# A change to a kernel

A Trainium2 kernel in raw Bass. Each change is traced through the code before it is run; then its result is given, and at the end why.

## The inputs

From the reference program:

~~~python
D_MODEL = 1024
BATCH = 1
SEQ = 1024
DEPTH = 1
GRID_W = 64
CTX_LEN = 256
N_MOD = 6
DIFF_HEADS = 4
DIFF_DH = 64
DIFF_VD = 2 * DIFF_DH
ATTN_WIDTH = DIFF_HEADS * DIFF_VD
HY_WIDTH = D_MODEL - ATTN_WIDTH
HY_ORDER = 2
HY_DIRS = 2
HY_EMB_DIM = 33
HY_BANDS = (HY_EMB_DIM - 1) // 2
HY_FILTER_ORDER = 64
HY_DECAY_TARGET = 1e-2
HY_FAST_DECAY_PCT = 0.3
HY_SLOW_DECAY_PCT = 1.5
Q_COLS = DIFF_HEADS * 2 * DIFF_DH
K_COLS = Q_COLS
V_COLS = ATTN_WIDTH
HY_COLS = (HY_ORDER + 1) * HY_WIDTH
IN_COLS = Q_COLS + K_COLS + V_COLS + HY_COLS
MIX_WIDTH = ATTN_WIDTH + HY_WIDTH
D_FF = 2816
SHORT_CONV = 3
ROPE_BASE = 10000.0
QBLOCK = 128
EPS = 1e-6
F32 = jnp.float32
CHUNK = 64
LEFT_CHUNKS = 8
HEAD_DIM = 64
N_HEADS_A = 8
N_HEADS_B = 8
WIDTH_A = N_HEADS_A * HEAD_DIM
WIDTH_B = N_HEADS_B * HEAD_DIM
MAX_REL = 128
N_REL = 2 * MAX_REL + 1
QUERY_BLOCK = 128
CONV_WIDTH = 3
IN_WIDTH = 3 * WIDTH_A + 3 * WIDTH_B + 2 * D_MODEL
_drawn_inputs = setup_inputs
def setup_inputs(seed=0):
    out = dict(first_inputs(seed))
    for name, value in second_inputs(seed + 1).items():
        if name != "x":
            out[name + "_2"] = value
    return out
def setup_inputs(seed=0):
    import zlib
    import numpy as np
    out = dict(_drawn_inputs(seed))
    spreads = {}
    factors = {'b_mod': 3.11,
     'norm_mix': 8.0,
     'norm_ffn': 8.0,
     'lam_q1': 8.0,
     'lam_k1': 8.0,
     'lam_q2': 5.138,
     'lam_k2': 22.221,
     'subln': 8.0,
     'hy_conv_b': 5.324,
     'hy_freq': 8.0,
     'hy_norm': 8.0,
     'ffn_conv_b': 8.0,
     'norm1_g_2': 5.795,
     'q_norm_g_2': 8.0,
     'k_norm_g_2': 8.0,
     'rel_bias_2': 6.343,
     'norm2_g_2': 3.804,
     'ffn_conv_b_2': 7.855}
    for name, (base, spread) in spreads.items():
        noise = np.random.default_rng([zlib.crc32(name.encode()), seed]).standard_normal(out[name].shape)
        drawn = base * np.exp(spread * noise) if base else spread * noise
        out[name] = __import__('jax').numpy.asarray(drawn.astype(out[name].dtype))
    for name, factor in factors.items():
        out[name] = (out[name] * factor).astype(out[name].dtype)
    return out
~~~

## The kernel

This version passes the check below. Parts that the changes do not touch are left out, as marked.

~~~python
from contextlib import ExitStack
import math
import numpy as np
import concourse.bass as bass
from concourse import mybir
F32 = mybir.dt.float32
F32R = mybir.dt.float32r
ALU = mybir.AluOpType
ACT = mybir.ActivationFunctionType
AX = mybir.AxisListType
S, D, C = 1024, 1024, 256
DFF = 2816
NF = DFF // 128
# ... lines 14 to 17 left out
LAM_INIT = 0.8 - 0.6 * math.exp(0.0)
SMALL = [("c", 8), ("c_ctx", 8), ("b_mod", 48), ("norm_mix", 8), ("norm_ffn", 8), ("subln", 1),
         ("hy_conv_w", 36), ("hy_conv_b", 12), ("hy_norm", 4), ("hy_skip", 8),
         ("ffn_conv_w", 3 * NF), ("ffn_conv_b", NF), ("final_norm", 8), ("norm1_g_2", 8),
         ("q_norm_g_2", 1), ("k_norm_g_2", 1), ("norm2_g_2", 8), ("ffn_conv_w_2", 6 * NF),
         ("ffn_conv_b_2", 2 * NF), ("hy_b1", 1), ("hy_b2", 1), ("hy_b3", 1), ("hy_freq", 1),
         ("lam_q1", 1), ("lam_k1", 1), ("lam_q2", 1), ("lam_k2", 1)]
SOFF = {}
_o = 0
for _n, _c in SMALL:
    SOFF[_n] = _o
    _o += _c
NSMALL = _o
SETS = {"wmod": 48, "wqkv": 12, "whyp": 12, "wout": 8, "up": 2 * NF, "down": NF,
        "proj2": 40, "br": 8, "wout2": 8, "up2": 2 * NF, "down2": NF,
# ... lines 33 to 50 stand in the diff
    for i in range(12):
        out.append(("whyp", i))
        one()
    while rest:
        one()
    for _ in range(2):
        out += [("dfwd", i) for i in range(8)] + [("dinv", i) for i in range(8)]
    out += [("wout", i) for i in range(8)]
    def ffn(up, down):
        h = NF // 2
        for fh in range(2):
            for f in range(fh * h, fh * h + h):
                out.append((up, f))
                out.append((up, NF + f))
# ... lines 65 to 71 left out
def build(nc, A, OUT):
    with ExitStack() as ctx:
        _build(nc, A, OUT, ctx)
def _build(nc, A, OUT, ctx):
    def sem(name):
        return ctx.enter_context(nc.semaphore(name))
    class Queue:
# ... lines 79 to 81 left out
        def wait(self, *toks):
            for s, v in flat(toks):
                if self.seen.get(id(s), 0) < v:
                    self.seen[id(s)] = v
                    self.e.wait_ge(s, v)
        def __call__(self, f, *toks, sig=True):
            self.wait(*toks)
            ins = f(self.e)
            self.k = self.k + 1
            if sig:
# ... lines 92 to 94 left out
        def here(self):
            return (self.sem, self.n)
# ... lines 97 to 106 left out
    pool, sp = Queue("pool", nc.gpsimd), Queue("sp", nc.sync)
    dma_n = {}
    dma_s = {}
    def dma(eng, key, dst, src, *toks):
        if key not in dma_s:
            dma_s[key], dma_n[key] = sem("d_" + key), 0
        if dma_n[key]:
            eng.wait((dma_s[key], dma_n[key]))
        eng.wait(*toks)
        dma_n[key] += 16
        eng.e.dma_start(dst, src).then_inc(dma_s[key], 16)
        return (dma_s[key], dma_n[key])
    def fence():
        PH.append((pe.k,act.k,dve.k))
        toks = [q.here() for q in (pe, act, dve, pool) if q.n] + [(dma_s[k], dma_n[k]) for k in dma_s if not k.startswith("raw")]
        for q in (act, dve, pool):
            q.wait(*toks)
    def sbx(stack, name, shape, dt=F32):
        return stack.enter_context(nc.sbuf_tensor(name, shape, dt))
    H = sbx(ctx, "H", [128, 2, 8, 1024], F32R)
    HL = sbx(ctx, "HL", [128, NH, 2, 1024], F32R)
    RAW = sbx(ctx, "RAW", [128, NR, 1024])
    small = sbx(ctx, "small", [128, NSMALL])
    ident = sbx(ctx, "ident", [128, 128])
    ones = sbx(ctx, "ones", [128, 128])
    modx = sbx(ctx, "modx", [128, 48])
    modc = sbx(ctx, "modc", [128, 16])
    gsc = sbx(ctx, "gsc", [128, 40])
    lamb = sbx(ctx, "lamb", [128, 8])
    PS = ctx.enter_context(nc.psum_tensor("PS", [128, 8, 512], F32))
    def scr(name, shape):
        return nc.dram_tensor(name, shape, F32, kind="Internal").ap()
    d_K = scr("scr_K", [16, 128, 1024])
    d_q = scr("scr_q", [4, 128, 1024])
    d_k = scr("scr_k", [4, 128, 1280])
    d_v = scr("scr_v", [10, 128, 512])
# ... lines 143 to 147 left out
    def sm(name, i=0, p=128):
        return small[0:p, SOFF[name] + i:SOFF[name] + i + 1]
    t_small = [dma(sp, "c0", small[:, :], A["small"][:, :]), dma(sp, "c1", ident[:, :], A["ident"][:, :])]
    t_ones = dve(lambda e: e.memset(ones[:, :], 1.0))
    sched = schedule()
    class Stream:
# ... lines 154 to 160 left out
        def pump(self):
            while self.nd < len(sched) and (self.nd < NR or self.raw_free[self.nd - NR] is not None):
                j = self.nd
                name, k = sched[j]
                src = A["w_" + name][k]
                self.load[j] = dma(sp, f"raw{j % NR}", RAW[:, j % NR, :], src, self.raw_free[j - NR] if j >= NR else None)
                self.nd += 1
            while self.ns < len(sched) and self.ns <= self.i + LA and self.ns < self.nd:
                j = self.ns
                if sched[j][0] == "wmod":
                    self.ns += 1
                    continue
                m = self.nsplit
                if m >= NH and (m - NH >= len(self.hl_free)):
                    break
                w = self.hl_free[m - NH] if m >= NH else None
                r, h = RAW[:, j % NR, :], HL[:, m % NH]
                t1 = act(lambda e, r=r, h=h: e.activation(h[:, 0, :], r, ACT.Copy), self.load[j], w)
                t2 = dve(lambda e, r=r, h=h: e.tensor_tensor(h[:, 1, :], r, h[:, 0, :].bitcast(F32), ALU.subtract),
                         self.load[j], w, t1)
                self.split[j] = [t1, t2]
                self.hl_slot[j] = m % NH
                self.raw_free[j] = [t1, t2]
                self.nsplit += 1
                self.ns += 1
                while self.nd < len(sched) and (self.nd < NR or self.raw_free[self.nd - NR] is not None):
                    q = self.nd
                    name, k = sched[q]
                    self.load[q] = dma(sp, f"raw{q % NR}", RAW[:, q % NR, :], A["w_" + name][k],
                                       self.raw_free[q - NR] if q >= NR else None)
                    self.nd += 1
        def take(self, name, k):
            assert sched[self.i] == (name, k), (sched[self.i], name, k)
            self.pump()
            j = self.i
            if name == "wmod":
                assert j in self.load
                return RAW[:, j % NR, :], self.load[j]
            return HL[:, self.hl_slot[j]], self.split[j]
        def done(self, tok):
            j = self.i
            if sched[j][0] == "wmod":
                self.raw_free[j] = [tok]
            else:
                self.hl_free.append([tok])
            self.i += 1
            self.pump()
    W = Stream()
    def mm(out, l, r, start, stop, toks=(), sig=False, grp=False):
        pe.k += (l.dtype == F32)
        return pe(lambda e: e.matmul(out, l, r, start=start, stop=stop, skip_group_check=grp), toks, sig=sig)
    def tr(out, x, toks=(), sig=False):
        return pe(lambda e: e.transpose(out, x, ident[:, :]), toks, sig=sig)
    bank = [None] * 8
    def mm3(out, lh, ll, rh, rl, first, last, toks=(), sig=False):
        mm(out, lh, rh, first, False, toks)
        mm(out, lh, rl, False, False)
        return mm(out, ll, rh, False, last, sig=sig)
    pair = [0]
    npair = [4]
    def next_pair():
        p = pair[0] % npair[0]
        pair[0] += 1
        return 2 * p
    def gemm_unit(unit, utok, rhs_h, rhs_l, rtok, nk=8, halves=2, width=512, koff=0):
        b = next_pair()
        for h in range(halves):
            o = PS[:, b + h, 0:width]
            for k in range(nk):
                w = slice((koff + k) * 128, (koff + k + 1) * 128)
                t = mm3(o, unit[:, 0, w], unit[:, 1, w], rhs_h(k, h), rhs_l(k, h), k == 0, k == nk - 1,
                        [utok, rtok[k], bank[b + h]], sig=(k == nk - 1))
        return b, t
    def Hh(k, h):
        return H[:, 0, k, h * 512:(h + 1) * 512]
    def Hl(k, h):
        return H[:, 1, k, h * 512:(h + 1) * 512]
    def two(b):
        return PS[:, b:b + 2, :].rearrange("p a n -> p (a n)")
    def split_to(hi, lo, src, toks, free=None):
# ... lines 241 to 330 stand in the diff
    cc = small[:, SOFF["c"]:SOFF["c"] + 16]
    t1 = act(lambda e: e.activation(sg[:, :], cc, ACT.Silu), t_small)
    tcs = [dve(lambda e, i=i: e.tensor_copy(csl[:, :, i], sg[:, 8 * i:8 * i + 8]), t1) for i in range(2)]
    tl = [dve(lambda e, i=i: e.tensor_tensor(lt[:, i:i + 1], sm(f"lam_q{i + 1}", 0, 64), sm(f"lam_k{i + 1}", 0, 64), ALU.mult), t_small) for i in range(2)]
    t = mm(PS[:, 6, 0:2], ones[0:64, :], lt[:, :], True, True, [tl, t_ones, bank[6]], sig=True)
    t = act(lambda e: e.activation(lamb[:, 0:2], PS[:, 6, 0:2], ACT.Exp), t)
    bank[6] = t
    t = dve(lambda e: e.tensor_tensor(lamb[:, 2:3], lamb[:, 1:2], lamb[:, 0:1], ALU.subtract), t)
    t_lam = dve(lambda e: e.tensor_scalar(lamb[:, 3:4], lamb[:, 2:3], LAM_INIT, None, ALU.subtract), t)
    t_sub = dve(lambda e: e.tensor_scalar(lamb[:, 4:5], sm("subln"), 1.0 - LAM_INIT, None, ALU.mult), t_small)
    def mod_unit(j):
        u, ut = W.take("wmod", j)
        for k in range(8):
            t = mm(PS[:, 7, 2 * j:2 * j + 2], u[:, k * 128:(k + 1) * 128], csl[:, k, :], k == 0, k == 7,
# ... lines 345 to 361 stand in the diff
            w = min(512, width - h)
            t = mm(PS[:, b + h // 512, 0:w], ones[:, :], acc[:, h:h + w], True, True, [toks, t_ones, bank[b + h // 512]], sig=True)
        src = two(b)[:, 0:width]
        t = dve(lambda e: e.tensor_scalar(R[:, 0:width], src, scale, EPS, ALU.mult, ALU.add), t)
# ... lines 366 to 371 stand in the diff
    v_ = sbx(heads, "v1", [128, 2, 10, 128])
    free_head = [None, None]
    tld = {}
    def load_head(h, *toks):
        s = h % 2
        w = [free_head[s], toks]
        tld[h] = [dma(pool, f"hq{s}", q_[0:64, s, 0, :], d_q[h][0:64], w), dma(pool, f"hr{s}", q_[64:128, s, 1, :], d_q[h][64:128], w),
                  dma(pool, f"hk{s}", k_[:, s, :], d_k[h], w),
                  dma(pool, f"hv{s}", v_[:, s], d_v[:, :, h * 128:(h + 1) * 128].rearrange("t p n -> p t n"), w), t_qz]
    with ExitStack() as g:
# ... lines 382 to 423 stand in the diff
            i = evn[0] % 6
            evn[0] += 1
            return i
        rest = list(range(16, 48))
        def one_mod():
            if rest:
                return mod_unit(rest.pop(0))
        def values(hsrc_h, hsrc_l, htok, ntile, name, first, dst, more):
            for u_ in range(4):
                u, ut = W.take(name, first + u_)
                for i in range(ntile):
                    for k in range(2):
                        kt = 2 * u_ + k
                        w = slice(k * 512, (k + 1) * 512)
                        t = mm3(PS[:, i, :], hsrc_h(kt, i), hsrc_l(kt, i), u[:, 0, w], u[:, 1, w], kt == 0, kt == 7,
                                [ut, htok[kt], bank[i]], sig=(k == 1))
                W.done(t)
                if more:
                    more()
            for i in range(ntile):
                s = evs()
                if i % 2:
                    te = act(lambda e, s=s, i=i: e.activation(ev[:, s, 0:512], PS[:, i, :], ACT.Copy), t, evf[s])
                else:
# ... lines 448 to 455 stand in the diff
            if upto > a:
                t = dve(lambda e, a=a: e.tensor_tensor(modx[:, a:upto], mv[:, 0, a:upto], small[:, b0 + a:b0 + upto], ALU.add), pe.here())
# ... lines 458 to 467 stand in the diff
            bank[b] = bank[b + 1] = traw
            def later():
                tt = None
                tp = pool(lambda e: e.tensor_tensor(ev[:, s2, :], ev[:, s, :], rope[:, 0, :], ALU.mult), traw, evf[s2], trp)
                for h in range(2):
                    sl = slice(h * 512, (h + 1) * 512)
                    t = mm(PS[:, 6, :], perm[:, :], ev[:, s, sl], True, True, [traw, trp, bank[6]], sig=True)
                    tt = dve(lambda e, sl=sl: e.tensor_tensor(ev[:, s, sl], PS[:, 6, :], rope[:, 1, sl], ALU.mult), t, tp, trp)
                    bank[6] = tt
                tt = dve(lambda e: e.tensor_tensor(ev[:, s, :], ev[:, s, :], ev[:, s2, :], ALU.add), tt, tp)
                evf[s2] = tt
                evf[s] = dma(pool, f"ev{s}", dst, ev[:, s, :], tt)
            return later
        later = None
        for n in range(8):
            u, ut = W.take("wqkv", n)
            b, tg = gemm_unit(u, ut, Hh, Hl, t_Hx)
            if n >= 4:
                bc = next_pair()
                for k in range(8):
                    w = slice(k * 128, (k + 1) * 128)
                    tgc = mm3(PS[:, bc, 0:256], u[:, 0, w], u[:, 1, w], Hc[:, 0, k, :], Hc[:, 1, k, :], k == 0, k == 7,
                              [t_Hc[k], bank[bc]], sig=(k == 7))
                W.done(tgc)
            else:
                W.done(tg)
# ... lines 494 to 496 left out
            if n >= 4:
                s = evs()
                te = dve(lambda e, s=s, bc=bc: e.tensor_copy(ev[:, s, 0:256], PS[:, bc, 0:256]), tgc, evf[s])
                bank[bc] = bank[bc + 1] = te
                evf[s] = dma(pool, f"ev{s}", d_k[n - 4][:, 0:256], ev[:, s, 0:256], te)
            one_mod()
        later()
        stored = [(dma_s[k], dma_n[k]) for k in dma_s if k[:2] == "ev"]
        load_head(0, stored)
        load_head(1, stored)
        cb, cw = SOFF["hy_conv_b"], SOFF["hy_conv_w"]
        for n in range(12):
            u, ut = W.take("whyp", n)
            b, tg = gemm_unit(u, ut, Hh, Hl, t_Hx)
            W.done(tg)
            s = evs()
            p = two(b)
            o = ev[:, s, :]
            w = [small[:, cw + 12 * i + n:cw + 12 * i + n + 1] for i in range(3)]
            t = act(lambda e, o=o, p=p, w=w, n=n: e.activation(o, p, ACT.Identity, bias=small[:, cb + n:cb + n + 1], scale=w[1]), tg, evf[s])
# ... lines 517 to 519 left out
            evf[s] = dma(pool, f"ev{s}", d_hy[n], o, t)
            one_mod()
        while rest:
            one_mod()
        t = flush_mod(48)
        nf = SOFF["norm_ffn"]
        t_mod2 = dve(lambda e: e.scalar_tensor_tensor(gsc[:, 16:24], modx[:, 32:40], 1.0, small[:, nf:nf + 8], ALU.add, ALU.mult), t)
        npair[0] = 4
        fence()
    ring = [0]
    def next_of(first):
        b = first + ring[0] % 2
        ring[0] += 1
# ... lines 533 to 541 stand in the diff
        t_E, t_Wt, tr_Wt = [[None, None], [None, None]], [None, None], [None, None]
        t_max = [None, None]
        t_exp = [[None, None], [None, None]]
        CH = [(0, 512), (512, 1024), (1024, 1280)]
        def scores(j, m):
            h, t = jobs[j]
            s, sj = h % 2, j % 2
            for c, (a, b) in enumerate(CH):
                tm = mm(PS[:, 3 * m + c, 0:b - a], q_[:, s, m, t * 128:(t + 1) * 128], k_[:, s, a:b], True, True,
                        [tld[h], bank[3 * m + c]], sig=(c == 2))
            pp = PS[:, 3 * m:3 * m + 3, :].rearrange("p a n -> p (a n)")[:, 0:1280]
            x = dve(lambda e: e.tensor_reduce(st[:, sj, m:m + 1], pp, AX.X, ALU.max), tm)
            t_max[m] = dve(lambda e: e.tensor_scalar(st[:, sj, 2 + m:3 + m], st[:, sj, m:m + 1], -0.125, None, ALU.mult), x)
        def exponents(j, m):
            sj = j % 2
            pp = PS[:, 3 * m:3 * m + 3, :].rearrange("p a n -> p (a n)")[:, 0:1280]
            x = act(lambda e: e.activation(E[:, sj, m, :], pp, ACT.Exp, bias=st[:, sj, 2 + m:3 + m], scale=0.125,
# ... lines 559 to 562 left out
        def combine(j):
            sj = j % 2
            x = dve(lambda e: e.reciprocal(st[:, sj, 6:8], st[:, sj, 4:6]), t_exp[sj])
            x1 = dve(lambda e: e.tensor_tensor(st[:, sj, 8:9], st[:, sj, 7:8], lamb[:, 3:4], ALU.mult), x, t_lam)
            x2 = dve(lambda e: e.tensor_scalar(Wt[:, sj, :], E[:, sj, 0, :], st[:, sj, 6:7], None, ALU.mult), x, tr_Wt[sj])
            x3 = dve(lambda e: e.scalar_tensor_tensor(Wt[:, sj, :], E[:, sj, 1, :], st[:, sj, 8:9], Wt[:, sj, :], ALU.mult, ALU.add), x1, x2)
            t_E[sj] = [x2, x3]
            t_Wt[sj] = x3
        t_WT, t_pv = [], [None]
        def turn(j, c):
# ... lines 573 to 576 left out
            for q in range(nb):
                kb = 4 * c + q
                tm = tr(PS[:, b, q * 128:(q + 1) * 128], Wt[:, sj, kb * 128:(kb + 1) * 128], [t_Wt[sj], bank[b]], sig=(q == nb - 1))
            dst = WT[:, 4 * c:4 * c + nb, i * 128:(i + 1) * 128]
            src = PS[:, b, 0:nb * 128].rearrange("p (k n) -> p k n", k=nb)
            x = act(lambda e: e.activation(dst, src, ACT.Copy), tm, t_pv[0])
            bank[b] = x
            t_WT.append(x)
            tr_Wt[sj] = tm
        t_ao = []
        done = {}
        def values_of(j):
# ... lines 589 to 591 left out
            for kb in range(10):
                tm = mm(PS[:, b, :], v_[:, s, kb, :], WT[:, kb, :], kb == 0, kb == 9, [t_WT, bank[b]], sig=(kb == 9))
# ... lines 594 to 596 left out
            x = dve(lambda e: e.tensor_copy(O[:, o, :], PS[:, b, :]), tm, done.get(j - 8))
            bank[b] = x
            y = act(lambda e: e.activation(sq[:, o, :], O[:, o, :], ACT.Square), x)
            done[j] = y
            if t == 7:
                free_head[s] = tm
                if h + 2 < 4:
                    load_head(h + 2)
        def norm_of(j):
# ... lines 606 to 608 left out
            x = mm(PS[:, b, :], ones[:, :], sq[:, o, :], True, True, [done[j], bank[b]], sig=True)
# ... lines 610 to 613 left out
            x = dve(lambda e: e.scalar_tensor_tensor(O[:, o, :], O[:, o, :], lamb[:, 4:5], sq[:, o, :], ALU.mult, ALU.mult), x, t_sub)
            sl = slice((t // 4) * 512, (t // 4 + 1) * 512)
            r = split_to(H[:, 0, h, sl], H[:, 1, h, sl], O[:, o, :], x)
            done[j] = r
            t_ao.append(r)
# ... lines 619 to 621 left out
        for j in range(35):
# ... lines 623 to 627 left out
                values_of(j - 2)
            if 0 < j < 33:
                turn(j - 1, 0)
            if j + 1 < 32:
                exponents(j + 1, 0)
                scores(j + 1, 1)
            if 0 < j < 33:
                turn(j - 1, 1)
                turn(j - 1, 2)
            if j + 1 < 32:
                exponents(j + 1, 1)
            if j % 4 == 2 and j > 4:
# ... lines 640 to 645 stand in the diff
        kt_ = sbx(g, "kt", [128, 2, 1024])
        tp_ = sbx(g, "tp", [128, 2, 1024])
        t_z = [dma(sp, f"z{c}", z[:, c, :], d_hy[c], act.here(), dve.here(), pool.here(), pe.here(), t_ao, [(dma_s[k], dma_n[k]) for k in ("ev0", "ev1", "ev2", "ev3", "ev4", "ev5")]) for c in range(4)]
        tpf, ktf = [None, None], [None, None]
        t_PM = None
        for o in range(2):
            for c in range(4):
                s = c % 2
                x1 = dve(lambda e, s=s, c=c: e.tensor_tensor(tp_[:, s, 0:512], z[:, c, 0:512], z[:, c, 1023:511:-1], ALU.add), t_z[c], tpf[s])
                x2 = dve(lambda e, s=s, c=c: e.tensor_tensor(tp_[:, s, 512:1024], z[:, c, 0:512], z[:, c, 1023:511:-1], ALU.subtract), t_z[c], tpf[s])
                for b in range(8):
                    tm = tr(PS[:, b, c * 128:(c + 1) * 128], tp_[:, s, b * 128:(b + 1) * 128], [x1, x2, bank[b]], sig=(b == 7))
                tpf[s] = tm
            t_P = []
            for st_ in range(4):
                for pm in range(2):
                    b = 4 * pm + st_
                    sl = slice(pm * 512, (pm + 1) * 512)
                    t1 = act(lambda e, b=b, sl=sl, st_=st_: e.activation(H[:, 0, 4 + st_, sl], PS[:, b, :], ACT.Copy), tm, t_PM)
                    t2 = dve(lambda e, b=b, sl=sl, st_=st_: e.tensor_tensor(H[:, 1, 4 + st_, sl], PS[:, b, :], H[:, 0, 4 + st_, sl].bitcast(F32), ALU.subtract), t1, t_PM)
                    bank[b] = t2
                    t_P.append([t1, t2])
            t_QR = []
            for ft in range(8):
                s = ft % 2
                tk = dma(pool, f"kt{s}", kt_[:, s, :], d_K[8 * o + ft], ktf[s])
                u, ut = W.take("dfwd", ft)
                b = 2 * (ft % 2)
                for pm in range(2):
                    for k in range(4):
                        w = slice(pm * 512 + k * 128, pm * 512 + (k + 1) * 128)
                        sl = slice(pm * 512, (pm + 1) * 512)
                        t = mm3(PS[:, b + pm, :], u[:, 0, w], u[:, 1, w], H[:, 0, 4 + k, sl], H[:, 1, 4 + k, sl], k == 0, k == 3,
                                [ut, t_P, bank[b + pm]], sig=(k == 3))
                W.done(t)
                U, V = PS[:, b, :], PS[:, b + 1, :]
                Kr, Ki = kt_[:, s, 0:512], kt_[:, s, 512:1024]
                a, c_ = tp_[:, s, 0:512], tp_[:, s, 512:1024]
                x1 = dve(lambda e, a=a, U=U, Kr=Kr: e.tensor_tensor(a, U, Kr, ALU.mult), t, tk, tpf[s])
                x2 = dve(lambda e, c_=c_, V=V, Kr=Kr: e.tensor_tensor(c_, V, Kr, ALU.mult), t, tk, tpf[s])
                x3 = dve(lambda e, Kr=Kr, V=V, Ki=Ki: e.tensor_tensor(Kr, V, Ki, ALU.mult), x1, x2)
# ... lines 687 to 694 left out
            for ft in range(8):
                u, ut = W.take("dinv", ft)
# ... lines 697 to 706 left out
            for c in range(4):
                s = c % 2
                tk = dma(pool, f"kt{s}", kt_[:, s, :], d_hy[4 + 4 * o + c], ktf[s])
# ... lines 710 to 712 left out
                x1 = dve(lambda e, z1=z1, a=a, sk=sk: e.scalar_tensor_tensor(z1, z1, sk, a, ALU.mult, ALU.add), t_z[c])
                x2 = dve(lambda e, z2=z2, a=a, sk=sk: e.scalar_tensor_tensor(z2, z2, sk, a, ALU.mult, ALU.add), t_z[c])
# ... lines 715 to 720 left out
        ta = None
        for c in range(4):
            if c == 0:
                ta = act(lambda e: e.activation(tp_[:, 0, :], z[:, 0, :], ACT.Square), t_z[0], tpf)
            else:
                t = act(lambda e, c=c: e.activation(tp_[:, 1, :], z[:, c, :], ACT.Square), t_z[c], tpf, ta)
                ta = dve(lambda e: e.tensor_tensor(tp_[:, 0, :], tp_[:, 0, :], tp_[:, 1, :], ALU.add), t, ta)
        tr_ = stat(kt_[:, 0, :], 0, tp_[:, 0, :], [ta, ktf], 4, 1024, 1.0 / 512)
        t_hy = []
        for c in range(4):
            gn = sm("hy_norm", c)
            x = dve(lambda e, c=c, gn=gn: e.scalar_tensor_tensor(z[:, c, :], z[:, c, :], gn, kt_[:, 0, :], ALU.mult, ALU.mult), tr_)
            t_hy.append(split_to(H[:, 0, 4 + c, :], H[:, 1, 4 + c, :], z[:, c, :], x, t_PM))
        t_H = [t_ao[2 * i:2 * i + 2] for i in range(4)] + t_hy
        fence()
    def out_proj(g, X, acc, tmp, xsrc, gate, units, t_H, key):
        ta = None
        tx = []
        fr = [None, None]
        fq = [None, None]
        t_in = {}
        for n in range(8):
            s = n % 2
            t_in[n] = dma(pool, f"{key}{s}", tmp[:, s, :], xsrc[n], fr[s])
            u, ut = W.take(units, n)
# ... lines 746 to 753 left out
            if n == 0:
                ta = act(lambda e: e.activation(acc[:, :], X[:, 0, :], ACT.Square), x)
            else:
                y = act(lambda e, n=n, s=s: e.activation(tmp[:, s, :], X[:, n, :], ACT.Square), x)
                ta = dve(lambda e, s=s: e.tensor_tensor(acc[:, :], acc[:, :], tmp[:, s, :], ALU.add), y, ta)
# ... lines 759 to 761 left out
    def to_H(X, R, tr_, tmp, gcol, shcol, hfree, toks=None):
        out = []
        fr = [None, None]
# ... lines 765 to 786 left out
        ta = None
        tx = []
# ... lines 789 to 870 left out
        X = sbx(g, "X1", [128, 8, 1024])
        acc = sbx(g, "acc1", [128, 1024])
# ... lines 873 to 903 left out
    q_ = sbx(heads, "q2", [128, 2, 2, 1024])
    k_ = sbx(heads, "k2", [128, 2, 1024])
# ... lines 906 to 917 left out
        ev = sbx(g, "ev2", [128, 6, 1024])
# ... lines 919 to 929 left out
        npair[0] = 3
# ... lines 931 to 996 left out
        npair[0] = 4
        fence()
    with ExitStack() as g:
        B = sbx(g, "B2", [128, 8, 640])
        NS = 5
        E = sbx(g, "E2", [128, NS, 1025])
        Sc = B[:, :, :].rearrange("p h n -> p (h n)").rearrange("p (s n) -> p s n", s=NS)
        bias_read = [None]
        WT = sbx(g, "WT2", [128, 8, 512])
# ... lines 1006 to 1010 left out
        t_H = [[], []]
# ... lines 1012 to 1156 left out
        hfree = pe.here()
        t_H = [split_to(H[:, 0, i, :], H[:, 1, i, :], mixed[:, i, :], tmx[i], hfree) for i in range(8)]
        fence()
    with ExitStack() as g:
        X = sbx(g, "X2", [128, 8, 1024])
        acc = sbx(g, "acc2", [128, 1024])
# ... lines 1163 to 1169 left out
        with ExitStack() as g2:
            tx, _ = ffn(g2, X, t_H, "up2", "down2", True, None, acc, True)
            sp.wait(tx)
# ... lines 1173 to 1175 left out
    K = {}
# ... lines 1177 to 1182 left out
    tok = np.arange(1024)
# ... lines 1184 to 1206 left out
    dl = np.abs(np.linspace(mn, mx, 2048, dtype=f32))
# ... lines 1208 to 1212 left out
    fr = np.arange(512)
# ... lines 1214 to 1227 left out
    for ft in range(8):
# ... lines 1229 to 1284 left out
    A, feed = {}, {}
    for n, a in arrays.items():
        A[n] = nc.dram_tensor(f"in_{n}", a.shape, mybir.dt.from_np(a.dtype), kind="ExternalInput").ap()
# ... lines 1288 to 1294 left out
~~~

## The check

Each version is built for the chip and then run in the instruction-level simulator with its race detector on. The run must end, and the outputs must be finite and agree with the reference within bounds. A version can fail by a data race, a semaphore race, a deadlock, NaN or inf, wrong values, a read of memory that it has not written, or a refusal by the build. The simulator fills memory that was never written with NaN and refuses most reads of bytes that still belong to an earlier tile.

## Change 1, to the kernel above

~~~diff
--- before.py
+++ after.py
@@ -33,18 +33,23 @@
         "fcos": 4, "fsin": 4, "dfwd": 8, "dinv": 8}
 def schedule():
     out = []
+    first = [("wmod", j) for j in range(16)]
+    out += first[:4]
+    first = first[4:]
     for _ in range(2):
-        out += [("fcos", i) for i in range(4)] + [("fsin", i) for i in range(4)]
-    out += [("wmod", j) for j in range(16)]
+        for f in [("fcos", i) for i in range(4)] + [("fsin", i) for i in range(4)]:
+            out.append(f)
+            if first:
+                out.append(first.pop(0))
     rest = [("wmod", j) for j in range(16, 48)]
     def one():
         if rest:
             out.append(rest.pop(0))
     for i in range(8, 12):
         out.append(("wqkv", i))
-        one()
     for i in range(8, 12):
         out.append(("wqkv", i))
+        one()
     for i in range(8):
         out.append(("wqkv", i))
         one()
@@ -241,90 +246,6 @@
         t1 = act(lambda e: e.activation(hi, src, ACT.Copy), toks, free)
         t2 = dve(lambda e: e.tensor_tensor(lo, src, hi.bitcast(F32), ALU.subtract), toks, free, t1)
         return [t1, t2]
-    with ExitStack() as g:
-        w4 = sbx(g, "w4", [64, 2048])
-        dl = sbx(g, "dl", [128, 2048])
-        zf = sbx(g, "zf", [33, 1024])
-        w1 = sbx(g, "w1", [33, 64])
-        w23 = sbx(g, "w23", [64, 128])
-        fcol = sbx(g, "fcol", [128, 16])
-        ha = [sbx(g, f"ha{i}", [64, 1024]) for i in range(4)]
-        win = sbx(g, "win", [128, 2, 1024])
-        hw = sbx(g, "hw", [128, 2, 1024])
-        eo = sbx(g, "eo", [128, 2, 1024])
-        ks = sbx(g, "ks", [128, 2, 512])
-        ko = sbx(g, "ko", [128, 4, 1024])
-        tc = [dma(sp, "c2", w4[:, :], A["hy_w4"][:, :]), dma(sp, "c3", dl[:, :], A["deltas"][:, :]),
-              dma(sp, "c4", zf[:, :], A["zf"][:, :]), dma(sp, "c5", w1[:, :], A["hy_w1"][:, :]),
-              dma(sp, "c6", w23[:, 0:64], A["hy_w2"][:, :]), dma(sp, "c7", w23[:, 64:128], A["hy_w3"][:, :]),
-              dma(sp, "c8", fcol[:, :], A["fcol"][:, :])]
-        MAG = 12582912.0
-        C1, C2 = 6.28125, 2 * math.pi - 6.28125
-        PIF = 3.1415925
-        cur, ct = zf, tc
-        for layer in range(3):
-            lhs = (w1[:, :], w23[:, 0:64], w23[:, 64:128])[layer]
-            K = 33 if layer == 0 else 64
-            for h in range(2):
-                tm = mm(PS[0:64, h, :], lhs, cur[0:K, h * 512:(h + 1) * 512], True, True, [ct, tc, bank[h]], sig=True)
-            pp = PS[0:64, 0:2, :].rearrange("p a n -> p (a n)")
-            a0, a1, a2 = ha[0], ha[1], ha[2 + layer % 2]
-            t = dve(lambda e, pp=pp, layer=layer: e.tensor_scalar(a0[:, :], pp, sm(f"hy_b{layer + 1}", 0, 64), sm("hy_freq", 0, 64), ALU.add, ALU.mult), tm, t_small)
-            bank[0] = bank[1] = t
-            t = dve(lambda e: e.tensor_scalar(a1[:, :], a0[:, :], 1.0 / (2 * math.pi), MAG, ALU.mult, ALU.add), t)
-            t = dve(lambda e: e.tensor_scalar(a1[:, :], a1[:, :], MAG, None, ALU.subtract), t)
-            t = dve(lambda e: e.scalar_tensor_tensor(a0[:, :], a1[:, :], -C1, a0[:, :], ALU.mult, ALU.add), t)
-            t = dve(lambda e: e.scalar_tensor_tensor(a0[:, :], a1[:, :], -C2, a0[:, :], ALU.mult, ALU.add), t)
-            t = dve(lambda e: e.tensor_scalar(a0[:, :], a0[:, :], PIF, -PIF, ALU.min, ALU.max), t)
-            ct = act(lambda e, a2=a2: e.activation(a2[:, :], a0[:, :], ACT.Sin), t)
-            cur = a2
-        h3, t_h3 = cur, ct
-        t_win, t_eo, t_hw = [None] * 2, [None] * 2, [None] * 2
-        t_ko = [None] * 4
-        t_used = None
-        for o in range(2):
-            t_H = []
-            for mt in range(8):
-                b = 4 + 2 * (mt % 2)
-                s = mt % 2
-                tw = act(lambda e, s=s, o=o, mt=mt: e.activation(win[:, s, :], dl[:, o * 1024:(o + 1) * 1024], ACT.Exp,
-                                                                scale=fcol[:, mt:mt + 1]), tc, t_hw[s])
-                for c in range(2):
-                    tm = mm(PS[:, b + c, :], h3[:, mt * 128:(mt + 1) * 128], w4[:, (2 * o + c) * 512:(2 * o + c + 1) * 512],
-                            True, True, [t_h3, tc, bank[b + c]], sig=True)
-                th = dve(lambda e, b=b, s=s: e.tensor_tensor(hw[:, s, :], two(b), win[:, s, :], ALU.mult), tm, tw, t_eo[s])
-                bank[b] = bank[b + 1] = th
-                t_hw[s] = th
-                te = dve(lambda e, s=s, mt=mt: e.scalar_tensor_tensor(eo[:, s, 0:512], hw[:, s, 512:1024], fcol[:, 8 + mt:9 + mt],
-                                                                    hw[:, s, 0:512], ALU.mult, ALU.add), th, t_H[mt - 2] if mt >= 2 else None, t_used)
-                tp = pool(lambda e, s=s: e.tensor_tensor(eo[:, s, 512:1024], hw[:, s, 0:512], hw[:, s, 512:1024], ALU.subtract),
-                          th, t_H[mt - 2] if mt >= 2 else None, t_used)
-                t_eo[s] = [te, tp]
-                t_H.append(split_to(H[:, 0, mt, :], H[:, 1, mt, :], eo[:, s, :], [te, tp], t_used))
-            for part in range(2):
-                for ft in range(4):
-                    u, ut = W.take(("fcos", "fsin")[part], ft)
-                    b = 2 * (ft % 2)
-                    off = part * 512
-                    for par in range(2):
-                        for k in range(4):
-                            kk = 4 * par + k
-                            w = slice(kk * 128, (kk + 1) * 128)
-                            t = mm3(PS[:, b + par, :], u[:, 0, w], u[:, 1, w], H[:, 0, kk, off:off + 512], H[:, 1, kk, off:off + 512],
-                                    k == 0, k == 3, [ut, t_H[kk], bank[b + par]], sig=(k == 3))
-                    W.done(t)
-                    s = ft % 2
-                    ti = ft % 2 * 2
-                    tk = act(lambda e, s=s, b=b: e.activation(ks[:, s, :], PS[:, b + 1, :], ACT.Copy), t)
-                    bank[b + 1] = tk
-                    x1 = dve(lambda e, s=s, b=b, ti=ti: e.tensor_tensor(ko[:, ti, 0:512], PS[:, b, :], ks[:, s, :], ALU.add), t, tk, t_ko[ti])
-                    x2 = dve(lambda e, s=s, b=b, ti=ti: e.tensor_tensor(ko[:, ti + 1, 0:512], PS[:, b, :], ks[:, s, :], ALU.subtract), t, tk, t_ko[ti + 1])
-                    bank[b] = x2
-                    act.wait(x2)
-                    t_ko[ti] = dma(pool, f"ko{ti}", d_K[8 * o + ft][:, off:off + 512], ko[:, ti, 0:512], x1)
-                    t_ko[ti + 1] = dma(pool, f"ko{ti + 1}", d_K[8 * o + 4 + ft][:, off:off + 512], ko[:, ti + 1, 0:512], x2)
-            t_used = pe.here()
-        fence()
     csl = sbx(ctx, "csl", [128, 8, 2])
     sg = sbx(ctx, "sgc", [128, 16])
     lt = sbx(ctx, "lt", [64, 2])
@@ -345,17 +266,6 @@
                    [ut, tcs, bank[7]], sig=(k == 7))
         W.done(t)
         return t
-    for j in range(16):
-        t = mod_unit(j)
-    b0 = SOFF["b_mod"]
-    mv = PS[:, 7, 0:96].rearrange("p (j c) -> p c j", c=2)
-    tx = dve(lambda e: e.tensor_tensor(modx[:, 0:16], mv[:, 0, 0:16], small[:, b0:b0 + 16], ALU.add), t, t_small)
-    tc_ = dve(lambda e: e.tensor_tensor(modc[:, 0:16], mv[:, 1, 0:16], small[:, b0:b0 + 16], ALU.add), t, t_small)
-    n0 = SOFF["norm_mix"]
-    nm = small[:, n0:n0 + 8]
-    t_gx = dve(lambda e: e.scalar_tensor_tensor(gsc[:, 0:8], modx[:, 8:16], 1.0, nm, ALU.add, ALU.mult), tx)
-    t_gc = dve(lambda e: e.scalar_tensor_tensor(gsc[:, 8:16], modc[:, 8:16], 1.0, nm, ALU.add, ALU.mult), tc_)
-    t_mod = [t_gx, t_gc, tx, tc_]
     def stat(R, b, acc, toks, n, width=1024, scale=1.0 / 1024):
         t = None
         for h in range(0, width, 512):
@@ -366,6 +276,142 @@
         bank[b] = bank[b + 1] = t
         t = act(lambda e: e.activation(R[:, 0:width], R[:, 0:width], ACT.Sqrt), t)
         return dve(lambda e: e.reciprocal(R[:, 0:width], R[:, 0:width]), t)
+    xs_ = ctx.enter_context(ExitStack())
+    X = sbx(xs_, "Xp", [128, 8, 1024])
+    Rx = sbx(xs_, "Rx", [128, 1024])
+    Rc = sbx(xs_, "Rc", [128, 256])
+    npair[0] = 3
+    with ExitStack() as g:
+        w4 = sbx(g, "w4", [64, 2048])
+        dl = sbx(g, "dl", [128, 2048])
+        zf = sbx(g, "zf", [33, 1024])
+        w1 = sbx(g, "w1", [33, 64])
+        w23 = sbx(g, "w23", [64, 128])
+        fcol = sbx(g, "fcol", [128, 16])
+        h3 = sbx(g, "h3", [64, 1024])
+        win = sbx(g, "win", [128, 2, 1024])
+        hw = sbx(g, "hw", [128, 2, 1024])
+        eo = sbx(g, "eo", [128, 2, 1024])
+        ks = sbx(g, "ks", [128, 2, 512])
+        ko = sbx(g, "ko", [128, 4, 512])
+        ha = [win[0:64, 0], win[0:64, 1], h3, hw[0:64, 0]]
+        xc = ko[:, :, :].rearrange("p a n -> p (a n)").rearrange("p (k n) -> p k n", k=8)
+        tc = [dma(sp, "c2", w4[:, :], A["hy_w4"][:, :]), dma(sp, "c3", dl[:, :], A["deltas"][:, :]),
+              dma(sp, "c4", zf[:, :], A["zf"][:, :]), dma(sp, "c5", w1[:, :], A["hy_w1"][:, :]),
+              dma(sp, "c6", w23[:, 0:64], A["hy_w2"][:, :]), dma(sp, "c7", w23[:, 64:128], A["hy_w3"][:, :]),
+              dma(sp, "c8", fcol[:, :], A["fcol"][:, :])]
+        W.pump()
+        txc = dma(sp, "xc", xc, A["ctxT"].rearrange("k p n -> p k n"))
+        txl = [dma(sp, f"x{i}", X[:, i, :], A["xT"][i]) for i in range(8)]
+        for j in range(2):
+            mod_unit(j)
+        sums = {}
+        def squares(i0, i1):
+            for i in range(i0, i1):
+                tiles = [(xc[:, j, :], Rc[:, :], 256, j) for j in range(2 * i, 2 * i + 2)] if i < 4 else []
+                for x, acc, w, j in [] if i >= 4 else tiles:
+                    add_square(x, acc, w, j, txc)
+                add_square(X[:, i, :], Rx[:, :], 1024, i, txl[i])
+        nsq = [0]
+        sq_free = [None, None]
+        def add_square(x, acc, w, i, tok):
+            if i == 0:
+                sums[w] = act(lambda e: e.activation(acc, x, ACT.Square), tok)
+                return
+            q = nsq[0] % 2
+            nsq[0] += 1
+            o = eo[:, q, 0:w]
+            t = act(lambda e: e.activation(o, x, ACT.Square), tok, sq_free[q])
+            sums[w] = sq_free[q] = pool(lambda e: e.tensor_tensor(acc, acc, o, ALU.add), t, sums[w])
+        MAG = 12582912.0
+        C1, C2 = 6.28125, 2 * math.pi - 6.28125
+        PIF = 3.1415925
+        cur, ct = zf, tc
+        for layer in range(3):
+            lhs = (w1[:, :], w23[:, 0:64], w23[:, 64:128])[layer]
+            K = 33 if layer == 0 else 64
+            b = next_pair()
+            for h in range(2):
+                tm = mm(PS[0:64, b + h, :], lhs, cur[0:K, h * 512:(h + 1) * 512], True, True, [ct, tc, bank[b + h]], sig=True)
+            pp = PS[0:64, b:b + 2, :].rearrange("p a n -> p (a n)")
+            a0, a1, a2 = ha[0], ha[1], ha[2 + layer % 2]
+            if layer:
+                mod_unit(1 + layer)
+            t = dve(lambda e, pp=pp, layer=layer: e.tensor_scalar(a0[:, :], pp, sm(f"hy_b{layer + 1}", 0, 64), sm("hy_freq", 0, 64), ALU.add, ALU.mult), tm, t_small)
+            bank[b] = bank[b + 1] = t
+            t = dve(lambda e: e.tensor_scalar(a1[:, :], a0[:, :], 1.0 / (2 * math.pi), MAG, ALU.mult, ALU.add), t)
+            t = dve(lambda e: e.tensor_scalar(a1[:, :], a1[:, :], MAG, None, ALU.subtract), t)
+            t = dve(lambda e: e.scalar_tensor_tensor(a0[:, :], a1[:, :], -C1, a0[:, :], ALU.mult, ALU.add), t)
+            t = dve(lambda e: e.scalar_tensor_tensor(a0[:, :], a1[:, :], -C2, a0[:, :], ALU.mult, ALU.add), t)
+            t = dve(lambda e: e.tensor_scalar(a0[:, :], a0[:, :], PIF, -PIF, ALU.min, ALU.max), t)
+            squares((0, 2, 5)[layer], (2, 5, 8)[layer])
+            ct = act(lambda e, a2=a2: e.activation(a2[:, :], a0[:, :], ACT.Sin), t)
+            cur = a2
+        t_h3 = ct
+        t_sq = [sums[1024], sums[256]]
+        t_win, t_eo, t_hw = [None] * 2, [None] * 2, [None] * 2
+        t_ko = [None] * 4
+        t_used = t_sq
+        nf_ = 4
+        for o in range(2):
+            t_H = []
+            for mt in range(8):
+                b = next_pair()
+                s = mt % 2
+                tw = act(lambda e, s=s, o=o, mt=mt: e.activation(win[:, s, :], dl[:, o * 1024:(o + 1) * 1024], ACT.Exp,
+                                                                scale=fcol[:, mt:mt + 1]), tc, t_hw[s])
+                for c in range(2):
+                    tm = mm(PS[:, b + c, :], h3[:, mt * 128:(mt + 1) * 128], w4[:, (2 * o + c) * 512:(2 * o + c + 1) * 512],
+                            True, True, [t_h3, tc, bank[b + c]], sig=True)
+                th = dve(lambda e, b=b, s=s: e.tensor_tensor(hw[:, s, :], two(b), win[:, s, :], ALU.mult), tm, tw, t_eo[s])
+                bank[b] = bank[b + 1] = th
+                t_hw[s] = th
+                te = dve(lambda e, s=s, mt=mt: e.scalar_tensor_tensor(eo[:, s, 0:512], hw[:, s, 512:1024], fcol[:, 8 + mt:9 + mt],
+                                                                    hw[:, s, 0:512], ALU.mult, ALU.add), th, t_H[mt - 2] if mt >= 2 else None, t_used)
+                tp = pool(lambda e, s=s: e.tensor_tensor(eo[:, s, 512:1024], hw[:, s, 0:512], hw[:, s, 512:1024], ALU.subtract),
+                          th, t_H[mt - 2] if mt >= 2 else None, t_used)
+                t_eo[s] = [te, tp]
+                t_H.append(split_to(H[:, 0, mt, :], H[:, 1, mt, :], eo[:, s, :], [te, tp], t_used))
+            if o == 0:
+                t_rx = stat(Rx, next_pair(), Rx, sums[1024], 8)
+                t_rc = stat(Rc, next_pair(), Rc, sums[256], 8, 256)
+            for part in range(2):
+                for ft in range(4):
+                    u, ut = W.take(("fcos", "fsin")[part], ft)
+                    b = next_pair()
+                    off = part * 512
+                    for par in range(2):
+                        for k in range(4):
+                            kk = 4 * par + k
+                            w = slice(kk * 128, (kk + 1) * 128)
+                            t = mm3(PS[:, b + par, :], u[:, 0, w], u[:, 1, w], H[:, 0, kk, off:off + 512], H[:, 1, kk, off:off + 512],
+                                    k == 0, k == 3, [ut, t_H[kk], bank[b + par]], sig=(k == 3))
+                    W.done(t)
+                    if nf_ < 16:
+                        t_last = mod_unit(nf_)
+                        nf_ += 1
+                    s = ft % 2
+                    ti = ft % 2 * 2
+                    tk = act(lambda e, s=s, b=b: e.activation(ks[:, s, :], PS[:, b + 1, :], ACT.Copy), t)
+                    bank[b + 1] = tk
+                    x1 = dve(lambda e, s=s, b=b, ti=ti: e.tensor_tensor(ko[:, ti, 0:512], PS[:, b, :], ks[:, s, :], ALU.add), t, tk, t_ko[ti])
+                    x2 = dve(lambda e, s=s, b=b, ti=ti: e.tensor_tensor(ko[:, ti + 1, 0:512], PS[:, b, :], ks[:, s, :], ALU.subtract), t, tk, t_ko[ti + 1])
+                    bank[b] = x2
+                    act.wait(x2)
+                    t_ko[ti] = dma(pool, f"ko{ti}", d_K[8 * o + ft][:, off:off + 512], ko[:, ti, 0:512], x1)
+                    t_ko[ti + 1] = dma(pool, f"ko{ti + 1}", d_K[8 * o + 4 + ft][:, off:off + 512], ko[:, ti + 1, 0:512], x2)
+            t_used = pe.here()
+        fence()
+    t = t_last
+    b0 = SOFF["b_mod"]
+    mv = PS[:, 7, 0:96].rearrange("p (j c) -> p c j", c=2)
+    tx = dve(lambda e: e.tensor_tensor(modx[:, 0:16], mv[:, 0, 0:16], small[:, b0:b0 + 16], ALU.add), t, t_small)
+    tc_ = dve(lambda e: e.tensor_tensor(modc[:, 0:16], mv[:, 1, 0:16], small[:, b0:b0 + 16], ALU.add), t, t_small)
+    n0 = SOFF["norm_mix"]
+    nm = small[:, n0:n0 + 8]
+    t_gx = dve(lambda e: e.scalar_tensor_tensor(gsc[:, 0:8], modx[:, 8:16], 1.0, nm, ALU.add, ALU.mult), tx)
+    t_gc = dve(lambda e: e.scalar_tensor_tensor(gsc[:, 8:16], modc[:, 8:16], 1.0, nm, ALU.add, ALU.mult), tc_)
+    t_mod = [t_gx, t_gc, tx, tc_]
     heads = ctx.enter_context(ExitStack())
     q_ = sbx(heads, "q1", [128, 2, 2, 1024])
     k_ = sbx(heads, "k1", [128, 2, 1280])
@@ -382,42 +428,26 @@
         Hc = sbx(g, "Hc", [128, 2, 8, 256], F32R)
         rope = sbx(g, "rope", [128, 2, 1024])
         perm = sbx(g, "perm", [128, 128])
-        gn = g.enter_context(ExitStack())
-        X = sbx(gn, "Xp", [128, 8, 1024])
-        xc = sbx(gn, "xc", [128, 8, 256])
-        ev, acc, R = q_[:, 0], q_[:, 1, 0, :], q_[:, 1, 1, :]
-        txl = [dma(sp, f"x{i}", X[:, i, :], A["xT"][i], act.here(), dve.here(), pool.here(), pe.here(), t_ko) for i in range(8)]
-        txc = dma(sp, "xc", xc[:, :, :], A["ctxT"].rearrange("k p n -> p k n"))
+        xc = k_[:, :, :].rearrange("p a n -> p (a n)")[:, 0:2048].rearrange("p (k n) -> p k n", k=8)
+        txc = dma(sp, "xc", xc, A["ctxT"].rearrange("k p n -> p k n"), act.here(), dve.here(), pool.here(), pe.here(), t_ko)
         trp = [dma(sp, "c9", rope[:, :, :], A["rope"][:, :, :]), dma(sp, "c10", perm[:, :], A["perm"][:, :])]
-        def norm_in(src, toks, n, width, gcol, shcol, Hd, hfree):
-            ta = None
-            fr = [None] * 2
+        def norm_in(src, toks, R, width, gcol, shcol, Hd, hfree):
             xs, gs, sh = ([f(i) for i in range(8)] for f in (src, gcol, shcol))
-            for i in range(8):
-                s, x = ev[:, i % 2, 0:width], xs[i]
-                if i == 0:
-                    ta = act(lambda e: e.activation(acc[:, 0:width], x, ACT.Square), toks[i], dve.here(), pe.here())
-                else:
-                    t = act(lambda e: e.activation(s, x, ACT.Square), toks[i], fr[i % 2])
-                    ta = dve(lambda e: e.tensor_tensor(acc[:, 0:width], acc[:, 0:width], s, ALU.add), t, ta)
-                    fr[i % 2] = ta
-            tr_ = stat(R, 4, acc, ta, n, width)
             out = []
             for i in range(8):
                 x, g_, h_, hi, lo = xs[i], gs[i], sh[i], Hd(0, i), Hd(1, i)
-                t = dve(lambda e: e.scalar_tensor_tensor(x, x, g_, R[:, 0:width], ALU.mult, ALU.mult), tr_, t_mod)
+                t = dve(lambda e: e.scalar_tensor_tensor(x, x, g_, R[:, 0:width], ALU.mult, ALU.mult), toks[i], t_rx, t_rc, t_mod)
                 t1 = act(lambda e: e.activation(hi, x, ACT.Identity, bias=h_), t, hfree)
                 t2 = dve(lambda e: e.scalar_tensor_tensor(lo, x, h_, hi.bitcast(F32), ALU.add, ALU.subtract), t1, hfree)
                 out.append([t1, t2])
             return out
-        t_Hc = norm_in(lambda i: xc[:, i, :], [txc] * 8, 8, 256, lambda i: gsc[:, 8 + i:9 + i], lambda i: modc[:, i:i + 1],
+        t_Hx = norm_in(lambda i: X[:, i, :], txl, Rx, 1024, lambda i: gsc[:, i:i + 1], lambda i: modx[:, i:i + 1],
+                       lambda h, i: H[:, h, i, :], None)
+        t_Hc = norm_in(lambda i: xc[:, i, :], [txc] * 8, Rc, 256, lambda i: gsc[:, 8 + i:9 + i], lambda i: modc[:, i:i + 1],
                        lambda h, i: Hc[:, h, i, :], None)
-        t_Hx = norm_in(lambda i: X[:, i, :], txl, 8, 1024, lambda i: gsc[:, i:i + 1], lambda i: modx[:, i:i + 1],
-                       lambda h, i: H[:, h, i, :], None)
         fence()
-        gn.close()
         t_qz = [dve(lambda e: e.memset(q_[64:128, :, 0, :], 0.0)), dve(lambda e: e.memset(q_[0:64, :, 1, :], 0.0))]
-        ev = sbx(g, "evp", [128, 6, 1024])
+        ev = X[:, 0:6]
         evf = [None] * 6
         evn = [0]
         def evs():
@@ -448,8 +478,6 @@
                     te = dve(lambda e, s=s, i=i: e.tensor_copy(ev[:, s, 0:512], PS[:, i, :]), t, evf[s])
                 bank[i] = te
                 evf[s] = dma(pool, f"ev{s}", dst(i), ev[:, s, 0:512], te)
-        values(lambda k, i: Hc[:, 0, k, i * 128:(i + 1) * 128], lambda k, i: Hc[:, 1, k, i * 128:(i + 1) * 128],
-               t_Hc, 2, "wqkv", 8, lambda i: d_v[i], one_mod)
         mods_done = [16]
         def flush_mod(upto):
             a = mods_done[0]
@@ -458,10 +486,10 @@
                 mods_done[0] = upto
                 bank[7] = t
                 return t
-        flush_mod(20)
         values(lambda k, i: H[:, 0, k, i * 128:(i + 1) * 128], lambda k, i: H[:, 1, k, i * 128:(i + 1) * 128],
                t_Hx, 8, "wqkv", 8, lambda i: d_v[2 + i], None)
-        npair[0] = 3
+        values(lambda k, i: Hc[:, 0, k, i * 128:(i + 1) * 128], lambda k, i: Hc[:, 1, k, i * 128:(i + 1) * 128],
+               t_Hc, 2, "wqkv", 8, lambda i: d_v[i], one_mod)
         def rope_job(b, tg, dst):
             s, s2 = evs(), evs()
             traw = act(lambda e: e.activation(ev[:, s, :], two(b), ACT.Copy), tg, evf[s])
@@ -533,9 +561,10 @@
         return b
     with ExitStack() as g:
         E = sbx(g, "E1", [128, 2, 2, 1280])
-        Wt = sbx(g, "Wt1", [128, 2, 1280])
-        WT = sbx(g, "WT1", [128, 10, 512])
-        O = sbx(g, "O1", [128, 2, 512])
+        xf = X[:, :, :].rearrange("p k n -> p (k n)")
+        WT = xf[:, 0:5120].rearrange("p (k n) -> p k n", k=10)
+        Wt = xf[:, 5120:7680].rearrange("p (s n) -> p s n", s=2)
+        O = Rx[:, :].rearrange("p (s n) -> p s n", s=2)
         sq = sbx(g, "sq1", [128, 2, 512])
         st = sbx(g, "st1", [128, 2, 12])
         jobs = [(h, t) for h in range(4) for t in range(8)]
@@ -640,6 +669,7 @@
                 norm_of(j - 3)
         fence()
     heads.close()
+    xs_.close()
     with ExitStack() as g:
         QR = sbx(g, "QR", [128, 2, 8, 1024], F32R)
         z = sbx(g, "z", [128, 4, 1024])
~~~

### Trace

Step 1. Hunks in order.
- schedule(): four "wmod" first, twelve interleaved after "fcos"/"fsin"; `one()` moves from the first "wqkv" 8..11 pass to the second.
- Filter block removed above `csl`, and the 16-unit mod loop with its `tx`, `tc_` chain removed there.
- New persistent `Xp`, `Rx`, `Rc`; filter block returns with `npair[0] = 3`, aliases `ha` and `xc`, squares on ACT/Pool, stats, interleaved `mod_unit`; the mod chain follows it.
- norm_in loses its sums; `xc` lives in `k_`, `ev = X[:, 0:6]`.
- `values` calls swapped; `flush_mod(20)` removed.
- Attention: `WT`, `Wt` in X, `O` in Rx; `xs_.close()` after `heads.close()`.

Step 2. Does the take order match the schedule? The schedule reads wmod 0..3, fcos0, wmod4, fcos1, wmod5, ..., fsin3, wmod11, fcos0, wmod12, ..., fcos3, wmod15, fsin0..3. The code takes mods 0,1, then `mod_unit(1 + layer)` gives 2 and 3, then each `W.done(t)` is followed by `mod_unit(nf_)` from 4 while `nf_ < 16`. First trip fcos0 then 4; middle fsin3 then 11; last fcos3 then 15. Then wqkv 8..11 alone (`more` is None), and wqkv 8..11 with 16..19. All match the assert.

Step 3. Can a take find its load or split missing? Item j loads once `raw_free[j-NR]` is set. At take j every earlier item is done; a wmod sets it in `done`, others at the split. For split number m, `hl_free` holds m entries at its take, so the break does not hold. The constants NR, NH, LA are left out, but the argument needs none. On sp, `W.pump()` queues the first NR raw loads, then xc and X loads without waits; later sp waits name tokens of instructions already issued. Every token comes from an earlier issued instruction, so no cycle forms.

Step 4. Space. Filter phase: 32768+4096+1024+8192+8192+4096+256+512+64+4096+8192+8192+8192+4096+8192 = 100160 bytes. The former norm phase held 16384+10240+10240+16384+8192+512+32768+8192 = 102912 above the same base (`csl`, `sg`, `lt` were there too). New norm phase: 37888+36864+25088 = 99840. Attention: 37888+36864+20480+4096+96 = 99424. All lie under the former peak. The stacks close in reverse order.

Step 5. Filter MLP aliases. a0 = win[0:64,0], a1 = win[0:64,1], a2 = h3, hw[0:64,0], h3. Layer 1 writes hw from h3's product; layer 2 writes h3 after its matmul read hw, through `tm`, DVE and `t`. The final result is in h3, as `t_h3` says. Then `tw` at mt=0 writes win[:,0] on ACT, which the final Sin just read on ACT with no wait between. Does that overwrite early? The Trainium skill's page on PSUM says the ScalarE queue is strict FIFO; the dependency is a write after a read, each output following the Sin's streamed inputs, not a read of fresh data. win[:,1] at mt=1: its DVE readers precede the clip that Sin waited for. `th` at mt=0 writes hw[:,0] after a `tm` issued behind the layer 2 matmul.

Step 6. Squares. Ranges (0,2),(2,5),(5,8); i<4 gives context tiles 0..7, each once. i=0 goes by ACT straight into Rx or Rc; later ones go through eo slot q, with ACT waiting `sq_free[q]` and Pool waiting `t, sums[w]`. The right side reads the old `sums[w]` before assignment. Pool touches only SBUF, the same partitions in and out, and waits on its predecessor. First reuse of eo: `te`, `tp` at mt 0,1 wait `t_used = t_sq`, the ends of both chains; each chain covers all its Pool reads.

Step 7. xc over ko: 4*512 = 8*256 floats. ACT reads wait `txc`. x1 and x2 write ko after `tk`, an ACT instruction behind every square, and after `t`, which waits t_H and so t_sq. The second load into `k_` waits act, dve, pool, pe `.here()` and `t_ko`, so the filter tensors beneath are done with; rope and perm follow on sp.

Step 8. stat(Rx, next_pair(), Rx, ...): can DVE overwrite Rx while PE reads? The write waits `t`, the last matmul, and TensorE completes matmuls in order; PE waited on sums[1024]. Rc has width 256, one trip. sums are divided by 1024 in both, with 8 tiles of 128.

Step 9. Banks. Pairs are 0, 2, 4 throughout, so mod accumulation in bank 7 is untouched by the filter. Layer, mt, fcos and stat all wait for the banks they write and set `bank[b]`, `bank[b + 1]`; `two(b)` stays in the pair. Each mod group starts anew and completes before the next; clearing bits does not clear data.

Step 10. Removed `flush_mod(20)`. H values write banks 0..7, so bank 7 is overwritten. Is anything unread lost? Mods 0..15 are read by `tx`, `tc_`, both in `t_mod`; the norm's DVE waits t_mod and PE waits htok, so the reads come first. Mods 16..19 now come after H values; their matmul waits `bank[7]`, the evacuation te. `mods_done` stays 16 and the later `flush_mod(48)` reads columns 16..47 at once; Hc values use banks 0,1, pairs 0..5, rope bank 6. No printed line reads modx[16:20] earlier.

Step 11. norm_in: H is rewritten with hfree None; the fence after the filter made act and dve wait `pe.here()`. `toks[i], t_rx, t_rc, t_mod` order x, R and gains. X was only read before. Context values use gsc[:, 8+i] and Rc.

Step 12. ev over X: the fence after norm_in puts act, dve and pool behind all reads of X before the first ev write. load_head overwrites `k_` from Pool, behind that fence and `stored`. t_qz zeroes q_, which xc no longer shares.

Step 13. Attention: 5120+2560 = 7680 of 8192 floats, WT and Wt disjoint; Rx gives O 2x512. Stores from ev are waited by the fence, whose list includes every non-raw DMA. Rx was last read in norm_in. QR and z may land on freed bytes: the fence and the waits of t_z cover both. Some lines of attention are left out, but they use the same view shapes.

Step 14. No fault found. The riskiest new access is H values overwriting bank 7 without a flush; `t_mod` in norm_in's DVE wait, reached by PE through htok, closes it. The same-queue Sin/Exp reuse of win is second. Forecast: it passes.

Verdict before the run: it passes the check (chance of passing: 83 in 100).

### Result

The version failed with a data race.

~~~text
RaceCondition: Single-core race (core 0)
WRITE(win) without proper synchronization with prior op READ(win) which is Activation instruction #23, but this WRITE is only synchronized with Activation instructions through #20.
Prior Instruction I-285 : ACT Activation wait:S[s_dve]>=28 out=[dt.float32@h3_set:[[1024, 64], [1, 1024]]] in=[dt.float32@win_set:[[2048, 64], [1, 1024]], 0, 1, 0] func=ActivationFunctionType.Sin  update:S[s_act]++1
Current Instruction I-293 : ACT Activation wait:S[d_c8]>=16 out=[dt.float32@win_set:[[2048, 128], [1, 1024]]] in=[dt.float32@dl_set:[[2048, 128], [1, 1024]], 0, dt.float32@fcol_set:[[16, 128], [1, 1]], 0] func=ActivationFunctionType.Exp  update:S[s_act]++1
~~~

## Trying a fix

The message sets an earlier READ of `win`, the `ACT.Sin` activation I-285 (#23), against a WRITE, the `ACT.Exp` activation I-293, synchronized with activations only through #20. Its input on 64 partitions at offset 0 is `a0 = win[0:64, 0]`; the output on 128 partitions is `win[:, 0, :]`, `tw` at `o = 0`, `mt = 0`. The Exp waits on `tc` (the message shows `d_c8`), while `t_hw[0]` is still None, so nothing waits for the Sin. Change 1 set this off by placing `ha[0]` in `win`; formerly they were separate tensors. Step 5 named the overlap but trusted ACT queue order, which does not order completion. A repair can make the Exp wait for the last Sin, whose token is `t_h3`. Waiting there keeps the alias. `win[:, 1]` is covered through the clip's token, `hw` and `h3` through `tm`, `eo` through `t_used`.

~~~diff
--- before.py
+++ after.py
@@ -360,5 +360,5 @@
                 s = mt % 2
                 tw = act(lambda e, s=s, o=o, mt=mt: e.activation(win[:, s, :], dl[:, o * 1024:(o + 1) * 1024], ACT.Exp,
-                                                                scale=fcol[:, mt:mt + 1]), tc, t_hw[s])
+                                                                scale=fcol[:, mt:mt + 1]), tc, t_h3, t_hw[s])
                 for c in range(2):
                     tm = mm(PS[:, b + c, :], h3[:, mt * 128:(mt + 1) * 128], w4[:, (2 * o + c) * 512:(2 * o + c + 1) * 512],
~~~

`t_h3` is the token of the layer 2 Sin, issued before every `tw`, so the first Exp now starts after the read of `win[0:64, 0]` has completed, and no cycle can form. The seen count drops the wait on later trips. Space, banks and values are unchanged. The remaining risk is a second race hidden behind this one, in the X, Rx or `k_` aliases; the fences and printed tokens appear to cover them, so a pass is likely. Chance of passing: 86 in 100.

The patched version passed the check.

The pass confirms that the missing order was on the first Exp of `tw`, and it shows no second race behind it. The patch cures the fault: `t_h3` is the token of the last Sin, the reader in question. The try says that ACT queue order "does not order completion"; more exactly, queue order does not make a later instruction wait until an earlier one has completed. Seeding `t_hw` with `t_h3` would serve as well. The patched version was not run on a chip.

## Why change 1 failed

The rule comes from the message: the checker demands a completion wait even between two ACT instructions where the later one overwrites what the earlier one reads. Before the change these two shared no bytes. Harm on a chip is unclear: the Trainium skill's PSUM page calls ScalarE's queue strict FIFO, which favours the read, but its ScalarE page says that back-to-back ACTIVATEs overlap by about 93 ns.

The trace in hindsight. Step 5 reached the exact pair and closed it wrongly: "The Trainium skill's page on PSUM says the ScalarE queue is strict FIFO; the dependency is a write after a read". It took queue order, with inputs streamed ahead of the outputs, as enough, where the checker asks that the Sin's completion be waited for. The printed code hinted at the check's demand: in the `dfwd` loop `x3` overwrites `Kr` and waits for `x1, x2`, although `x1` and `x2`, which read it, run on the same engine, DVE.

Step 7 holds, and it shows the contrast: `x1` and `x2` wait for `tk`, a count on the ACT semaphore that is reached only after the increments of every earlier square. That is a wait for completion, which the first Exp did not have for the Sin.

Step 6 holds: each accumulation on Pool waits for the one before, and `tiles` gives the context index j from 0 to 7 once each. Step 12 errs in one aside, that `xc` "no longer shares" `q_`: before the change `ev`, `acc` and `R` lay in `q_`, while `xc` was a tensor of its own. The conclusion stands, since nothing of the new norm phase lies in `q_`. Step 14 ranked the faulty reuse second and dismissed it.

To carry over. When a change aliases scratch onto another buffer, look for a completion wait, direct or through other tokens, from the last reads and writes of the old use to the first new writer, even if both run on one engine. A first-trip token that is `None` is where such a wait is easily missing; strict FIFO order did not satisfy this checker.
